# A change to a kernel

A Trainium2 kernel in raw Bass. Each change is traced through the code before it is run; then its result is given, and at the end why.

## The inputs

From the reference program:

~~~python
D_MODEL = 1024
BATCH = 1
SEQ = 512
DEPTH = 2
GRID_W = 64
CTX_LEN = 256
N_EVEN = (DEPTH + 1) // 2
N_ODD = DEPTH // 2
EPS = 1e-6
ML_HEADS = 4
ML_DK = 64
ML_DV = 128
ML_CHUNK = 64
SC_WIDTH = D_MODEL // 2
CONV_K = 3
HYB_SIZES = (ML_HEADS * ML_DK, ML_HEADS * ML_DK, ML_HEADS * ML_DV, ML_HEADS * ML_DV, 4 * ML_HEADS, SC_WIDTH, SC_WIDTH, SC_WIDTH)
HYB_IN = sum(HYB_SIZES)
HYB_OUT = ML_HEADS * ML_DV + SC_WIDTH
ATT_HEADS = 16
KV_HEADS = 4
HEAD_DIM = 64
ATT_IN = (ATT_HEADS + 2 * KV_HEADS) * HEAD_DIM
Q_BLOCK = 128
ROPE_THETA = 10000.0
MLP_HIDDEN = 4 * D_MODEL
D_MIX = D_MODEL
D_POOL = D_MIX // 2
D_SGU = D_MIX // 2
POOL_WINDOWS = (2, 4, 8, 16)
N_POOL_GROUPS = len(POOL_WINDOWS)
POOL_GROUP_DIM = D_POOL // N_POOL_GROUPS
CHUNK = 128
SGU_HEADS = 4
SGU_HEAD_DIM = D_SGU // SGU_HEADS
D_IN = D_POOL + 2 * D_SGU
D_FF = 2816
CONV_WIDTH = 3
N_MOD = 6
DEEPNORM_ALPHA = (2.0 * DEPTH) ** 0.25
DEEPNORM_BETA = (8.0 * DEPTH) ** -0.25
LN_EPS = 1e-5
def setup_inputs(seed=0):
    out = dict(first_inputs(seed))
    for name, value in second_inputs(seed + 1).items():
        if name != "x":
            out[name + "_2"] = value
    return out
def setup_inputs(seed=0):
    import zlib
    import numpy as np
    out = dict(_drawn_inputs(seed))
    spreads = {}
    factors = {'mlstm_norm_g': 4.865, 'q_norm_g': 8.0, 'k_norm_g': 8.0}
    for name, (base, spread) in spreads.items():
        noise = np.random.default_rng([zlib.crc32(name.encode()), seed]).standard_normal(out[name].shape)
        drawn = base * np.exp(spread * noise) if base else spread * noise
        out[name] = __import__('jax').numpy.asarray(drawn.astype(out[name].dtype))
    for name, factor in factors.items():
        out[name] = (out[name] * factor).astype(out[name].dtype)
    return out
~~~

## The kernel

This version passes the check below. Parts that the changes do not touch are left out, as marked.

~~~python
from contextlib import ExitStack
import numpy as np
import concourse.bass as bass
from concourse import mybir
ALU = mybir.AluOpType
ACT = mybir.ActivationFunctionType
AX = mybir.AxisListType
F32 = mybir.dt.float32
F32R = mybir.dt.float32r
P = 128
D = 1024
KD = D // P
NC, NX = 256, 512
NT = NC + NX
TT = NT // P
MH, DK, DV = 4, 64, 128
SCW = 512
HID = 4096
AH, KVH, HD = 16, 4, 64
# ... lines 20 to 26 left out
GW = 36
PADW = NT + 4
N_HYB, N_OUT, N_MLP, N_ATT, N_MIX = 25, 8, 64, 12, 12
# ... lines 30 to 33 left out
T_ATT = T_MLP0 + N_MLP
T_AOUT = T_ATT + N_ATT
T_MLP1 = T_AOUT + N_OUT
T_S = T_MLP1 + N_MLP
# ... lines 38 to 52 left out
C_ID, C_ONE, C_BD, C_ROT, C_MF, C_MB, C_TRI, C_RC = [P * i for i in range(8)]
CON_N = 7 * P + 64
class At:
    def __init__(self, c, i=None, s=0):
        self.c, self.i, self.s = c, i, s
    def __add__(self, n):
        return At(self.c + n, self.i, self.s)
    def __mod__(self, n):
        assert self.i is None or self.s % n == 0
        return self.c % n
    def __floordiv__(self, n):
        assert self.i is None or self.s % n == 0
        return At(self.c // n, self.i, self.s // n)
    def times(self, n):
        return At(self.c * n, self.i, self.s * n)
    def value(self):
        return self.c if self.i is None else self.i * self.s + self.c
    def positive(self):
        assert self.i is None or self.c > 0, "a loop's first wait would be for nothing"
        return self.c > 0
def wait(eng, sem, at):
    if not isinstance(at, At):
        at = At(at)
    if at.positive():
        eng.wait_ge(sem, at.value())
def build(nc, xin, cvec, wstream, adaw, firstw, vecs_d, consts_d, rope_d, poolw_d, sguw_d, rows_d, out):
    ctx = ExitStack()
    with ctx:
        def sb(name, shape, dt=F32, where=ctx):
            return where.enter_context(nc.sbuf_tensor(name, shape, dt))
        def sem(name):
            return ctx.enter_context(nc.semaphore(name))
        X = sb("X", [P, KD, NT])
# ... lines 86 to 92 left out
        VEC = sb("VEC", [P, VEC_N])
        CON = sb("CON", [P, CON_N])
# ... lines 95 to 97 left out
        GAIN = sb("GAIN", [P, 2, 2, 2, KD])
        OFFS = sb("OFFS", [P, 2, KD])
        LNA = sb("LNA", [P, 4, KD])
        SQ = sb("SQ", [P, 2, NT])
        T = sb("T", [P, 2, PADW])
        RS = sb("RS", [P, NT])
        ACOL = sb("ACOL", [P, TT, GW])
        small = sb("small", [P, 56])
        RCOL = small[:, 32:56]
        ident = CON[:, C_ID:C_ID + P]
        ones = CON[:, C_ONE:C_ONE + P]
        blockones = CON[:, C_BD:C_BD + P]
        rotate = CON[:, C_ROT:C_ROT + P]
# ... lines 111 to 127 left out
        DN = sb("DN", [P, 2, TT], where=hyb)
# ... lines 129 to 136 left out
        p1.close()
        p2 = ExitStack()
        mixa = [sb("mixa_hi", [P, 4, NT], F32R, p2), sb("mixa_lo", [P, 4, NT], F32R, p2)]
        mixb = [sb("mixb_hi", [P, 4, NT], F32R, p2), sb("mixb_lo", [P, 4, NT], F32R, p2)]
        p2.close()
        hyb.close()
        MD, PD, KW, HT = X[:, 0, :], X[:, 1, :], (X[:, 2, :], X[:, 3, :]), [X[:, 4 + h, :] for h in range(MH)]
        p4 = ExitStack()
        h1 = [sb("h1_hi", [P, KD, NT], F32R, p4), sb("h1_lo", [P, KD, NT], F32R, p4)]
        hid0 = [sb("hid0_hi", [P, CH, NT], F32R, p4), sb("hid0_lo", [P, CH, NT], F32R, p4)]
        p4.close()
        att = ExitStack()
        AQ = sb("AQ", [P, 8, NX], where=att)
# ... lines 150 to 160 stand in the diff
        PR = sb("PR", [P, 4, NT], where=p6)
        PT = sb("PT", [P, 2, 2 * TT, 2, P], where=p6)
        RZ = sb("RZ", [P, NX], where=p6)
        AO = sb("AO", [P, NX], where=p6)
        NM = sb("NM", [P, 64], where=p6)
        ZS = sb("ZS", [P, 64], where=p6)
        ZR = sb("ZR", [P, 64], where=p6)
        p6.close()
        att.close()
        p7 = ExitStack()
        h3 = [sb("h3_hi", [P, KD, NX], F32R, p7), sb("h3_lo", [P, KD, NX], F32R, p7)]
        hid1 = [sb("hid1_hi", [P, CH, NX], F32R, p7), sb("hid1_lo", [P, CH, NX], F32R, p7)]
# ... lines 173 to 178 left out
        PA = sb("PA", [P, SGH, PAD + NX], where=p9)
        PS = sb("PS", [P, 2, PAD + NX], where=p9)
# ... lines 181 to 193 left out
        B4 = ctx.enter_context(nc.psum_tensor("B4", [P, 1024], F32))
        B6 = ctx.enter_context(nc.psum_tensor("B6", [P, 1024], F32))
        SB = (G[0], G[1], B4)
        def turned_at(n, part):
            return B6[:, 0:NX] if part == 0 else SB[(2 * n + 1) % 3][:, NX * (part - 1):NX * part]
        def ps(bank, a, b):
            return bank[:, NC + a:NC + b]
        first_in = [sem(f"first_in{i}") for i in range(N_FIRST // 3)]
        col_sigmoid, col_silu, first_done = map(sem, ("col_sigmoid", "col_silu", "first_done"))
        w_raw = [sem(f"w_raw{i}") for i in range(4)]
        ada_raw = [sem(f"ada_raw{i}") for i in range(2)]
        const_in, c2_in = map(sem, ("const_in", "c2_in"))
        x_in = [sem(f"x_in{i}") for i in range(2)]
        c_in, small_in, late_in, out_dma = map(sem, ("c_in", "small_in", "late_in", "out_dma"))
        w_hi, w_lo, tile_done = map(sem, ("w_hi", "w_lo", "tile_done"))
        tile_free = [sem(f"tile_free{i}") for i in range(2)]
        ada_used, silu_done, silu_ready = map(sem, ("ada_used", "silu_done", "silu_ready"))
        cb_free, mods, vlink = map(sem, ("cb_free", "mods", "vlink"))
        src_ready, hid_ready = map(sem, ("src_ready", "hid_ready"))
        sq_ready, acc_used, std_ready, rstd_ready, nt_ready, nhi_ready = map(
            sem, ("sq_ready", "acc_used", "std_ready", "rstd_ready", "nt_ready", "nhi_ready"))
        col_done, spread_done, var_ready, ln_f_ready = map(sem, ("col_done", "spread_done", "var_ready", "ln_f_ready"))
        gate_step, turned, turn_used = map(sem, ("gate_step", "turned", "turn_used"))
        x_back = [sem(f"x_back{i}") for i in range(2)]
        cu_done, acol_ps, acol_ready = map(sem, ("cu_done", "acol_ps", "acol_ready"))
        wb_args, wb_ready, bp_ready, qs_clear = map(sem, ("wb_args", "wb_ready", "bp_ready", "qs_clear"))
        k_turned, kw_ready, cloc_done, st_ready = map(sem, ("k_turned", "kw_ready", "cloc_done", "st_ready"))
        m_ps, md_ready, e_ready, d_ready, qs_ready = map(sem, ("m_ps", "md_ready", "e_ready", "d_ready", "qs_ready"))
        sc_done, sh_ready, p_ready, pv_done, den_ready, num_used = map(
            sem, ("sc_done", "sh_ready", "p_ready", "pv_done", "den_ready", "num_used"))
        hsq_ready, hsum_ready, hstd_ready, hrstd_ready, hscaled, ht_turned, so_ready, mix_ready = map(
# ... lines 225 to 232 stand in the diff
        az_ready, az_done, az_used, apv_used = map(sem, ("az_ready", "az_done", "az_used", "apv_used"))
        ln_hi_ready, ln_x_ready, ln_t_ready = map(sem, ("ln_hi_ready", "ln_x_ready", "ln_t_ready"))
        pooled, pool_done, v_turned, v_turn_used = map(sem, ("pooled", "pool_done", "v_turned", "v_turn_used"))
        v_var, v_std, v_normed, tri_ready, gated_ps, gated_ready, mix_hi, gate_hi = map(
            sem, ("v_var", "v_std", "v_normed", "tri_ready", "gated_ps", "gated_ready", "mix_hi", "gate_hi"))
        e_sq, e_acc, e_a_done, e_a_used, e_col, e_var, e_std, e_rstd, e_spread = map(
            sem, ("e_sq", "e_acc", "e_a_done", "e_a_used", "e_col", "e_var", "e_std", "e_rstd", "e_spread"))
        e_t, e_hi, e_src, x_up = map(sem, ("e_t", "e_hi", "e_src", "x_up"))
        ffconv0, ffconv, ffgelu, ffhi = map(sem, ("ffconv0", "ffconv", "ffgelu", "ffhi"))
        FULL, LAT = (0, NT), (NC, NT)
        def parts(rng):
            return [(0, NC), (NC, NT)] if rng == FULL else [(NC, NT)]
# ... lines 245 to 251 left out
        def freed(eng, t):
            wait(eng, tile_free[t % 2], t // 2 + 1)
# ... lines 254 to 260 left out
        def blk(i):
            return slice(P * i, P * (i + 1))
        def place(bank, k, parts_=slice(0, P)):
            at = 512 * (k // 3) + (DV + 1) * (k % 3)
            return bank[parts_, at:at + DV + 1]
# ... lines 266 to 272 left out
        def _(sp):
            sp.dma_start(VEC[:, :], vecs_d).then_inc(small_in, 16)
            for v in range(2):
                sp.dma_start(CB[:, v, :], cvec[v]).then_inc(c_in, 16)
            for n in range(0, N_FIRST, 3):
                sp.dma_start(FIRST[:, n:n + 3, :], firstw[:, n:n + 3, :]).then_inc(first_in[n // 3], 16)
                if n == 0:
                    sp.dma_start(X[:, 0:4, :], xin[:, 0:4, :]).then_inc(x_in[0], 16)
                if n == 3:
                    sp.dma_start(CON[:, :], consts_d).then_inc(const_in, 16)
                    sp.dma_start(X[:, 4:8, :], xin[:, 4:8, :]).then_inc(x_in[1], 16)
            def load(t):
                wait(sp, tile_done, t + -3)
                s = t % 4
                sp.dma_start(Wraw[:, s, :], wstream[bass.ds(t.value(), 1), :, :].rearrange("a p n -> p (a n)")
                             if t.i is not None else wstream[unit(t.c)]).then_inc(w_raw[s], 16)
            def stream(a, b):
                n = (b - a) // 4
                if n > 1:
                    with sp.Fori(0, n) as i:
                        for j in range(4):
                            load(At(a + j, i, 4))
                for u in range(a + (4 * n if n > 1 else 0), b):
                    load(At(u))
            for u in range(4):
                load(At(u))
            for u in range(4, N_HYB + 3):
                load(At(u))
            sp.wait_ge(pv_done, 2 * MH)
            sp.dma_start(X[:, 0:4, :], xin[:, 0:4, :]).then_inc(x_back[0], 16)
            for u in range(N_HYB + 3, T_HOUT + 6):
                load(At(u))
            sp.wait_ge(src_ready, 8 * S_MIX + 8)
            sp.dma_start(X[:, 4:8, :], xin[:, 4:8, :]).then_inc(x_back[1], 16)
# ... lines 307 to 313 stand in the diff
                sp.wait_ge(src_ready, 8 * s_set(l, 0) + 8)
                sp.dma_start(POW[:, :, :], poolw_d[l]).then_inc(late_in, 16)
                sp.dma_start(SW[:, :, :], sguw_d[l]).then_inc(late_in, 16)
                sp.dma_start(ROW[:, :, :], rows_d[l]).then_inc(late_in, 16)
                stream(t0 + 4, t0 + N_S)
            for p in range(2):
                for k in range(KD):
                    sp.wait_ge(ln_x_ready, KD * p + k + 1)
                    sp.dma_start(out[:, k, cols(p)], X[:, k, NC + 256 * p:NC + 256 * (p + 1)]).then_inc(out_dma, 16)
            sp.wait_ge(out_dma, 2 * 16 * KD)
        @block.gpsimd
        def _(pool):
            def load(n):
                wait(pool, ada_used, n + -(N_FIRST + 1))
                pool.dma_start(Araw[:, n % 2, :], adaw[bass.ds(n.value(), 1), :, :].rearrange("a p n -> p (a n)")
                               if n.i is not None else adaw[n.c]).then_inc(ada_raw[n % 2], 16)
            for n in range(2):
                load(At(N_FIRST + n))
            with pool.Fori(0, (2 * ADA - N_FIRST - 2) // 2) as i:
                for j in range(2):
                    load(At(N_FIRST + 2 + j, i, 2))
            pool.wait_ge(cb_free, 1)
            pool.dma_start(CB[:, 0, :], cvec[2]).then_inc(c2_in, 16)
            with pool.Fori(0, ADA) as i:
                for j in range(2):
                    load(At(2 * ADA + j, i, 2))
        @block.tensor
        def _(pe):
            def product(t, src, rng, kt=KD):
                wait(pe, w_lo, t + 1)
                wait(pe, tile_free[t % 2], t // 2)
                s = t % 4
                for a, b in parts(rng):
                    for k in range(kt):
                        hi, lo = src(k)
                        wh, wl = Whi[:, s, k * P:(k + 1) * P], Wlo[:, s, k * P:(k + 1) * P]
                        o = ps(G[t % 2], a, b)
# ... lines 351 to 354 left out
            def first_products(t, src, rng, sem, at, kt=KD, between=None, order=None):
                lag = 3 if rng == FULL else 4
                for n in range(kt + lag):
                    if between is not None:
                        between(n)
                    for e, nth in ((0, n), (1, n - lag)):
# ... lines 361 to 365 left out
                        if nth == 0:
                            wait(pe, w_lo, u + 1)
                            wait(pe, tile_free[u % 2], u // 2)
                        if e == 0:
                            pe.wait_ge(sem, (at + (nth + 1)).value())
                        hi, lo = src(k)
                        wh, wl = Whi[:, s, k * P:(k + 1) * P], Wlo[:, s, k * P:(k + 1) * P]
                        for a, b in parts(rng):
                            o = ps(G[u % 2], a, b)
# ... lines 375 to 438 left out
            def edge_end(e, t0, src, kt):
                for p in range(2):
                    for j in range(4):
                        t = At(t0 + j)
                        if p == 0:
                            wait(pe, w_lo, t + 1)
                            if j < 2:
                                wait(pe, tile_free[t % 2], t // 2)
                            else:
                                pe.wait_ge(e_a_used, 4 * e + j - 1)
                        elif j >= 2:
                            wait(pe, tile_free[t % 2], t // 2)
# ... lines 451 to 457 left out
            def edge_start(e, t0, src, sset):
                for p in range(2):
                    for k in range(KD):
                        for u in range(2):
                            t = At(t0 + u)
                            if k == 0:
# ... lines 464 to 466 left out
                                else:
                                    wait(pe, tile_free[t % 2], t // 2)
# ... lines 469 to 480 left out
            def turn(n, first, count):
                freed(pe, At(5 + n if n < 4 else T_ATT + n - 4))
                wait(pe, turn_used, n)
# ... lines 484 to 521 left out
            def gate_columns():
# ... lines 523 to 527 left out
                for d in range(2):
                    for h in range(MH):
                        sel = ident[0:GW, 32 * d + h:32 * d + h + 1].to_broadcast([GW, P])
                        at = 2 * TT * GW + TT * (MH * d + h)
# ... lines 532 to 544 left out
            def chunk_states(j, d):
                pe.wait_ge(kw_ready, 2 * j + 2)
                pe.wait_ge(turn_used, 2 * j + 2)
# ... lines 548 to 572 left out
            def scores(h):
                kb = DK * (h % 2)
                if h == 0:
                    pe.wait_ge(turn_used, 4)
                else:
                    pe.wait_ge(num_used, 2 * h)
                for i in range(TT):
                    last = pe.matmul(B6[:, NC + P * i:NC + P * (i + 1)], HK[kb:kb + DK, h // 2, blk(i)],
                                     HQ[kb:kb + DK, h // 2, blk(i)], start=True, stop=True)
                last.then_inc(sc_done, 1)
            def numerators(q):
# ... lines 584 to 589 left out
                for i in range(TT):
                    k = WALK[d].index(i)
                    last = pe.matmul(place(B6, i), PD[:, blk(i)], HV[:, i, h, :], start=True, stop=(k == 0))
                    if k > 0:
                        last = pe.matmul(place(B6, i), QS[:, h % 2, blk(i)], ST[:, d, k - 1, :], start=False, stop=True)
                last.then_inc(pv_done, 1)
            def turn_head(h):
                pe.wait_ge(hscaled, h + 1)
                wait(pe, mix_ready, h)
                for i in range(TT):
                    last = pe.transpose(B4[:, NC + P * i:NC + P * (i + 1)], HT[h][:, blk(i)], ident)
                last.then_inc(ht_turned, 1)
            for t in range(2, N_HYB):
                product(At(t), src, FULL)
# ... lines 604 to 624 left out
                if k < 3 or k == 7:
                    return mixa[0][:, min(k, 3), :], mixa[1][:, min(k, 3), :]
                return mixb[0][:, k - 3, :], mixb[1][:, k - 3, :]
            def last_head(n):
                if n == 2:
                    turn_head(MH - 1)
            first_products(At(T_HOUT), mixed, FULL, src_ready, At(8 * S_MIX), between=last_head, order=HOUT_K)
            for m in range(2, KD):
                product(At(T_HOUT + m), mixed, FULL)
            norm_stats(1, FULL)
            mlp(T_MLP0, h1, hid0, FULL, S_N1, H_M0)
            norm_stats(2, FULL)
            src = tiles(h2)
# ... lines 638 to 646 stand in the diff
                for qt in range(4):
                    col = 8 * (n - 2) + 2 * qt
# ... lines 649 to 665 stand in the diff
                    first_products(At(T_ATT), src, FULL, src_ready, At(8 * S_N2))
                elif t > 1:
# ... lines 668 to 683 stand in the diff
                if n == 0:
                    pe.wait_ge(tile_free[0], (T_AOUT + 1) // 2)
                    pe.wait_ge(tile_free[1], T_AOUT // 2)
                if n == 1:
                    pe.wait_ge(qk_std, 3)
                wait(pe, aexp_done, 2 * n - 1)
                wait(pe, at_used_act, 2 * n - 2)
                wait(pe, at_used_dve, n - 1)
                for a, b in ((0, 512), (512, NT)):
                    for e in range(2):
                        kb = HD * e
                        last = pe.matmul(SB[(2 * n + e) % 3][:, a:b], AQ[kb:kb + HD, j, qt * P:(qt + 1) * P],
                                         AK[kb:kb + HD, j // 4, a:b], start=True, stop=True)
                        if b == NT:
                            last.then_inc(as_done, 1)
            def turn_probs(n, part):
                pe.wait_ge(aexp_done, 2 * n + (1 if part == 0 else 2))
                if part == 0:
                    if n == 0:
                        pe.wait_ge(qk_ready, 10)
# ... lines 704 to 706 left out
                for u in range(4):
                    e, i = divmod(4 * part + u, TT)
                    last = pe.transpose(o[:, u * P:(u + 1) * P], PR[:, (2 * n + e) % 4, i * P:(i + 1) * P], ident)
                last.then_inc(at_done, 1)
            def spread_sums(j):
                pe.wait_ge(az_ready, j + 1)
                pe.wait_ge(at_used_act, 2 * min(4 * j + 4, 2 * AH - 1) + 1)
                for qt in range(4):
                    for e in range(2):
                        col = 8 * j + 2 * qt + e
                        last = pe.matmul(B6[HD * e:HD * (e + 1), qt * P:(qt + 1) * P],
                                         ZR[:, col:col + 1].to_broadcast([P, HD]), ident, start=True, stop=True)
                last.then_inc(az_done, 1)
            def attend(r, i):
# ... lines 721 to 726 left out
                for e in range(2):
                    g = 2 * (j // 4) + e
                    last = pe.matmul(B6[HD * e:HD * (e + 1), 512 + 2 * P * half:512 + 2 * P * (half + 1)],
                                     AV[:, i, g * HD:(g + 1) * HD], PT[:, r % 2, TT * e + i, :, :],
# ... lines 731 to 755 left out
            for l in range(2):
                t0 = T_S + l * N_S
                src = latent(hs)
                def pool_product(g):
                    pe.wait_ge(pooled, 4 * l + g + 1)
                    if g == 0:
                        pe.wait_ge(late_in, 16 + 48 * (l + 1))
# ... lines 763 to 819 left out
        def _(act):
# ... lines 821 to 827 left out
            def square(n, k, rng):
# ... lines 829 to 831 left out
                dst = RS if k == 0 else SQ[:, k % 2, :]
                act.activation(dst[:, a:b], X[:, k, a:b], ACT.Square).then_inc(sq_ready, 1)
# ... lines 834 to 838 left out
            def norm(n, rng, par, which):
                deviation(n, rng)
                dst = (h0, h1, h2, h3)[n]
# ... lines 842 to 849 left out
            def mlp(t0, hid, rng, h0_, after, edge=None):
                a0, b0 = rng
                off = 0 if rng == FULL else NC
                def chunk(i, c0, last=False):
                    for j in range(CH):
# ... lines 855 to 858 left out
                        act.activation(T[:, j % 2, a0:b0], g, ACT.Relu).then_inc(tile_free[t % 2], 1)
# ... lines 860 to 878 left out
            def edge_square(e, p, k):
# ... lines 880 to 884 left out
                dst = RS[:, c] if k == 0 else SQ[:, k % 2, c]
                act.activation(dst, X[:, k, NC + c.start:NC + c.stop], ACT.Square).then_inc(e_sq, 1)
# ... lines 887 to 938 left out
            def ln_upper(e):
                l, which = divmod(e - 1, 2)
                def upper(p, k):
                    act.wait_ge(e_t, 16 * e + 8 * p + k + 1)
                    scale, bias = GAIN[:, l, 1, which, k:k + 1], OFFS[:, which, k:k + 1]
                    x = X[:, k, NC + 256 * p:NC + 256 * (p + 1)]
                    act.activation(hs[0][:, k, cols(p)], x, ACT.Identity, scale=scale, bias=bias).then_inc(e_hi, 1)
# ... lines 946 to 950 left out
                    act.activation(SQ[:, k % 2, cols(p)], x, ACT.Identity, scale=scale, bias=bias).then_inc(e_hi, 1)
# ... lines 952 to 964 left out
            for v in range(2):
                act.activation(SQ[:, v, 0:NT], CB[:, v, 0:NT], ACT.Sigmoid).then_inc(silu_done, 1)
# ... lines 967 to 978 left out
            def columns():
# ... lines 980 to 984 left out
                act.activation(STAB[:, :, :], B4[:, TT * GW:2 * TT * GW].rearrange("p (i g) -> p i g", g=GW), ACT.Exp,
                               scale=-1.0).then_inc(acol_ready, 1)
            def keep_scores(h):
# ... lines 988 to 990 left out
                act.activation(SH[:, :], ps(B6, 0, NT), ACT.Copy, scale=DK ** -0.5).then_inc(sh_ready, 1)
# ... lines 992 to 1009 left out
            def forward_part(q):
                act.wait_ge(den_ready, q + 1)
                for i in range(TT):
                    last = act.activation(HT[q // 2][:, blk(i)], place(B6, i)[:, 0:DV], ACT.Copy,
                                          scale=DN[:, 0, i:i + 1])
                last.then_inc(num_used, 1)
            def head_square(h):
                act.wait_ge(num_used, 2 * h + 2)
                wait(act, hsum_ready, h)
                act.activation(RS[:, :], HT[h], ACT.Square).then_inc(hsq_ready, 1)
# ... lines 1020 to 1023 left out
            for t in range(N_HYB):
                evac(At(t))
                g = ps(G[t % 2], a, b)
                if t == 0:
# ... lines 1028 to 1030 left out
                    act.activation(rows[1][0:GW, :], g[64:64 + GW, :], ACT.Identity,
                                   bias=VEC[64:64 + GW, gb:gb + 1]).then_inc(tile_free[0], 1)
                    act.wait_ge(tile_free[0], 1)
                    act.activation(rows[2][0:GW, :], rows[1][0:GW, :], ACT.Abs).then_inc(gate_step, 1)
                    act.wait_ge(gate_step, 2)
                    act.activation(rows[2][0:GW, :], rows[2][0:GW, :], ACT.Exp, scale=-1.0).then_inc(gate_step, 1)
                    act.wait_ge(gate_step, 3)
                    act.activation(rows[2][0:GW, :], rows[2][0:GW, :], ACT.Ln, bias=1.0).then_inc(gate_step, 1)
                elif t < 3:
                    act.activation(HQ[:, t - 1, :], g, ACT.Copy).then_inc(tile_free[t % 2], 1)
                elif t < 5:
                    act.activation(HK[:, t - 3, :], g, ACT.Copy).then_inc(tile_free[t % 2], 1)
                elif t < 9:
                    n = t - 5
                    wait(act, turned, n - 1)
                    act.activation(T[:, n % 2, 0:NT], g, ACT.Copy).then_inc(tile_free[t % 2], 1)
                elif t < 17 and t % 2 == 1:
                    n = (t - 9) // 2
                    wait(act, cu_done, n - 1)
                    act.activation(SQ[:, n % 2, 0:NT], g, ACT.Copy).then_inc(tile_free[1], 1)
                elif t >= 21:
# ... lines 1052 to 1054 left out
                    act.activation(SQ[:, h % 2, 0:NT], g, ACT.Sigmoid).then_inc(tile_free[t % 2], 1)
# ... lines 1056 to 1077 left out
            for m in range(KD):
                split_hi(At(T_HOUT + m + 2))
                if m:
                    freed(act, At(T_HOUT + m - 1))
                    square(1, m - 1, FULL)
            freed(act, At(T_HOUT + KD - 1))
            square(1, KD - 1, FULL)
            norm(1, FULL, 0, 1)
            def last_chunk(k):
                square(2, k, FULL)
# ... lines 1088 to 1092 left out
            mlp(T_MLP0, hid0, FULL, H_M0, last_chunk)
            act.wait_ge(mods, 3)
            norm(2, FULL, 1, 0)
            for t in range(N_ATT):
                evac(At(T_ATT + t))
                g = G[(T_ATT + t) % 2]
                if t < 2:
                    n = 4 + t
                    wait(act, turned, n - 1)
                    act.activation(T[:, n % 2, 0:NT], ps(g, 0, NT), ACT.Copy).then_inc(
                        tile_free[(T_ATT + t) % 2], 1)
                else:
                    n = t - 2
                    a, b = FULL if t < 4 else LAT
                    if n < 2:
                        act.wait_ge(turned, 6)
                    elif n < 4:
                        wait(act, qk_n, n - 1)
                    else:
                        wait(act, qk_ready, n - 1)
                    if n < 2:
                        act.activation(T[:, n % 2, a:b], ps(g, a, b), ACT.Copy).then_inc(
                            tile_free[(T_ATT + t) % 2], 1)
                        freed(act, At(T_ATT + t))
                        wait(act, qk_stat, n - 1)
                        act.activation(SQ[:, n % 2, a:b], T[:, n % 2, a:b], ACT.Square).then_inc(qk_sq, 1)
                    else:
                        wait(act, qk_stat, n - 1)
                        act.activation(SQ[:, n % 2, a:b], ps(g, a, b), ACT.Square).then_inc(qk_sq, 1)
                        act.wait_ge(qg_ready, 1)
# ... lines 1123 to 1132 stand in the diff
                           bias=VEC[:, VEC_AT["eps"]:VEC_AT["eps"] + 1]).then_inc(qk_std, 1)
            def weigh(e):
                act.wait_ge(amax_ready, e + 1)
                if e >= 4:
                    n = (e - 4) // 2
                    act.wait_ge(at_done, 3 * n + 2 + e % 2)
                act.activation(PR[:, e % 4, :], SB[e % 3][:, 0:NT], ACT.Exp, bias=NM[:, e:e + 1],
                               scale=QR[:, e:e + 1], accum_out=ZS[:, e:e + 1]).then_inc(aexp_done, 1)
            def keep_sums(j):
                act.wait_ge(az_done, j + 1)
                wait(act, apv_used, j)
                act.activation(RZ[:, :], B6[:, 0:NX], ACT.Copy).then_inc(az_used, 1)
            def attended_upper(j):
# ... lines 1146 to 1167 left out
            def enter(k):
                if k == 0:
                    act.wait_ge(mods, 4)
                act.activation(T[:, k % 2, 0:NX], X[:, k, NC:NT], ACT.Identity, scale=GAIN[:, 0, 0, 0, k:k + 1],
                               bias=MOD[:, 0, 0, k:k + 1]).then_inc(ln_f_ready, 1)
                act.activation(hs[0][:, k, :], X[:, k, NC:NT], ACT.Identity, scale=GAIN[:, 0, 0, 0, k:k + 1],
                               bias=MOD[:, 0, 0, k:k + 1]).then_inc(ln_hi_ready, 1)
            mlp(T_MLP1, hid1, LAT, H_M1, enter, edge=0)
            for l in range(2):
                t0 = T_S + l * N_S
                def pooled_upper(g):
                    act.wait_ge(pool_done, 4 * l + g + 1)
                    pscale = VEC_AT["pool_scale"] + 4 * l + g
                    act.activation(ms[0][:, g, :], B6[:, 512 * (g % 2):512 * (g % 2) + NX], ACT.Copy,
                                   scale=VEC[:, pscale:pscale + 1]).then_inc(mix_hi, 1)
# ... lines 1183 to 1185 left out
                for t in range(N_MIX):
                    evac(At(t0 + t))
                    g = half(G[(t0 + t) % 2]) if l == 1 and t < 2 else ps(G[(t0 + t) % 2], NC, NT)
                    free = tile_free[(t0 + t) % 2]
# ... lines 1190 to 1197 left out
                    if t == 5:
                        act.wait_ge(v_var, l + 1)
                        act.activation(small[:, 24:28], small[:, 16:24].rearrange("p (c s) -> p c s", s=2)[:, :, 1],
                                       ACT.Sqrt, bias=VEC[:, VEC_AT["ln_eps"]:VEC_AT["ln_eps"] + 1]).then_inc(v_std, 1)
# ... lines 1202 to 1211 left out
                for c0, n_up in ((0, CH), (1, CH), (2, NF - 2 * CH)):
                    for j in range(n_up):
# ... lines 1214 to 1217 left out
                        act.activation(GP[:, j % 2, 2:2 + NX], g, ACT.Copy).then_inc(tile_free[t % 2], 1)
# ... lines 1219 to 1224 left out
                        act.activation(hid2[0][:, j, :], SQ[:, j % 2, 0:NX], ACT.Copy).then_inc(ffhi, 1)
# ... lines 1226 to 1231 left out
        def _(dve):
            links = [0]
            def link(ins):
                links[0] += 1
                ins.then_inc(vlink, 1)
                dve.wait_ge(vlink, links[0])
# ... lines 1238 to 1254 left out
            def vec(name, n=0, w=1):
                return VEC[:, VEC_AT[name] + n:VEC_AT[name] + n + w]
# ... lines 1257 to 1266 left out
            def add_squares(n, k, rng, total=False):
# ... lines 1268 to 1274 left out
                dve.tensor_tensor(RS[:, a:b], RS[:, a:b], SQ[:, k % 2, a:b], ALU.add).then_inc(acc_used, 1)
            def norm(n, rng, par, which):
                off = 0 if n < 3 else NC
                dst = (h0, h1, h2, h3)[n]
                c0, c1 = rng[0] // P, rng[1] // P
                dve.wait_ge(std_ready, n + 1)
                dve.reciprocal(RCOL[:, c0:c1], RCOL[:, c0:c1]).then_inc(rstd_ready, 1)
# ... lines 1282 to 1303 left out
            def add_residual(t, m, rng, par, gate):
# ... lines 1305 to 1310 left out
                last.then_inc(tile_free[t % 2], 1)
# ... lines 1312 to 1351 left out
            def edge(e, t0, gate, middle, shift, lower, more=True):
                l = max(e - 1, 0) // 2
                def add(p, k):
# ... lines 1355 to 1364 left out
                    dve.tensor_tensor(RS[:, c], RS[:, c], SQ[:, k % 2, c], ALU.add).then_inc(e_acc, 1)
# ... lines 1366 to 1376 left out
                def moments(p):
# ... lines 1378 to 1390 left out
                    else:
                        dve.reciprocal(rc(0), rc(0)).then_inc(e_rstd, 1)
                for m in range(4):
# ... lines 1394 to 1397 left out
                    dve.scalar_tensor_tensor(out=X[:, m, NC:NT], in0=ps(G[t % 2], NC, NT), scalar=gate(m),
                                             in1=X[:, m, NC:NT], op0=ALU.mult, op1=ALU.add).then_inc(tile_free[t % 2], 1)
# ... lines 1400 to 1477 left out
            for v in range(2):
                dve.wait_ge(silu_done, 2 * v + 2)
                dve.tensor_tensor(CB[:, v, 0:NT], CB[:, v, 0:NT], SQ[:, v, 0:NT], ALU.mult).then_inc(silu_ready, 1)
# ... lines 1481 to 1617 left out
            for t in range(N_HYB):
# ... lines 1619 to 1632 left out
                if 6 <= t < 10:
                    n = t - 6
                    dve.wait_ge(turned, n + 1)
                    dve.tensor_copy(HV[:, :, n, 0:DV],
                                    B6[:, 0:NT].rearrange("p (i c) -> p i c", c=P)).then_inc(turn_used, 1)
# ... lines 1638 to 1642 left out
                if 9 <= t < 17 and t % 2 == 0:
# ... lines 1644 to 1649 left out
                    dve.tensor_tensor(T[:, 0, 1:1 + NC], SQ[:, j % 2, 0:NC], ps(g, 0, NC), ALU.mult)
                    link(dve.tensor_tensor(T[:, 0, 3 + NC:3 + NT], SQ[:, j % 2, NC:NT], ps(g, NC, NT), ALU.mult))
                    dve.sem_inc(tile_free[t % 2], 1)
                    dve.sem_inc(cu_done, 1)
                    y = CY[:, j, 1:771]
                    link(dve.tensor_scalar(y, T[:, 0, 0:770], vec("conv_w", j), None, ALU.mult))
                    for k in (1, 2):
                        link(dve.scalar_tensor_tensor(out=y, in0=T[:, 0, k:k + 770], scalar=vec("conv_w", 4 * k + j),
                                                      in1=y, op0=ALU.mult, op1=ALU.add))
                if 17 <= t < 21:
                    j = t - 17
                    dve.wait_ge(tile_done, t + 1)
                    dve.tensor_tensor(CY[:, j, 1:1 + NC], CY[:, j, 1:1 + NC], ps(g, 0, NC), ALU.mult)
                    link(dve.tensor_tensor(CY[:, j, 3 + NC:3 + NT], CY[:, j, 3 + NC:3 + NT], ps(g, NC, NT), ALU.mult))
                    dve.sem_inc(tile_free[t % 2], 1)
# ... lines 1665 to 1694 left out
            for m in range(KD):
                if m % 4 == 0:
                    dve.wait_ge(x_back[m // 4], 16)
                add_residual(At(T_HOUT + m), m, FULL, 0, 2)
                if m:
                    add_squares(1, m - 1, FULL)
            add_squares(1, KD - 1, FULL)
            norm(1, FULL, 0, 1)
            def next_mods(m):
                if m == 5:
                    dve.wait_ge(ada_used, 2 * ADA - N_FIRST)
                    dve.sem_inc(cb_free, 1)
                    add_bias(1, 1, 2, 0, ADA)
                    gains(1, 1, 0, 2)
                    gains(1, 1, 1, 2)
                    dve.sem_inc(mods, 1)
            mlp(T_MLP0, hid0, FULL, H_M0, 0, 1, 1, 2, next_mods, lambda k: add_squares(2, k, FULL))
            dve.wait_ge(silu_done, 6)
            dve.tensor_tensor(CB[:, 0, 0:NT], CB[:, 0, 0:NT], T[:, 0, 0:NT], ALU.mult).then_inc(silu_ready, 1)
# ... lines 1714 to 1737 stand in the diff
                if 1 <= t < 3:
                    n = 4 + t - 1
# ... lines 1740 to 1758 stand in the diff
                link(dve.tensor_reduce(NM[:, e:e + 1], SB[e % 3][:, 0:NT], AX.X, ALU.max, negate=True))
                dve.tensor_tensor(NM[:, e:e + 1], NM[:, e:e + 1], QR[:, e:e + 1], ALU.mult).then_inc(amax_ready, 1)
            def invert_sums(j):
                dve.wait_ge(aexp_done, 8 * j + 8)
                dve.reciprocal(ZR[:, 8 * j:8 * j + 8], ZS[:, 8 * j:8 * j + 8]).then_inc(az_ready, 1)
            def attended(j):
                dve.wait_ge(apv_done, 2 * j + 2)
                dve.wait_ge(az_used, j + 1)
                wait(dve, src_ready, 8 * S_AO + j)
                wait(dve, ao_hi_ready, j)
                dve.tensor_tensor(AO[:, :], B6[:, NX:2 * NX], RZ[:, :], ALU.mult).then_inc(apv_used, 1)
            def attended_lower(j):
                dve.wait_ge(ao_hi_ready, j + 1)
                dve.tensor_tensor(ao[1][:, j, :], AO[:, :], ao[0][:, j, :].bitcast(F32),
# ... lines 1773 to 1778 stand in the diff
                    top(2 * n + 3)
                if n % 2 == 0:
                    wait(dve, apv_done, n // 2 - 1)
                dve.wait_ge(at_done, 3 * n + 3)
                dve.tensor_copy(PT[:, n // 2 % 2, 8:12, n % 2, :],
                                turned_at(n, 2).rearrange("p (i t) -> p i t", t=P)).then_inc(at_used_dve, 1)
                if n % 4 == 3:
                    invert_sums(n // 4)
                if n % 4 == 1 and n > 4:
                    attended(n // 4 - 1)
                if n % 4 == 2 and n > 4:
                    attended_lower(n // 4 - 1)
# ... lines 1791 to 1797 left out
            def fold_norm(n, lng, lnb, ln, nxt, which):
                if nxt is not None:
                    scale1, shift = GAIN[:, nxt, 0, which, :], MOD[:, nxt, 0, 24 * which:24 * which + 8]
                    link(dve.tensor_tensor(GAIN[:, n // 2, 1, n % 2, :], scale1, vec(lng, 8 * ln, 8), ALU.mult))
                    link(dve.tensor_tensor(OFFS[:, n % 2, :], scale1, vec(lnb, 8 * ln, 8), ALU.mult))
                    link(dve.tensor_tensor(OFFS[:, n % 2, :], OFFS[:, n % 2, :], shift, ALU.add))
                f = ALPHA if nxt is not None else 1.0
                link(dve.tensor_scalar(LNA[:, 0, :], vec(lng, 8 * ln, 8), f, None, ALU.mult))
                link(dve.tensor_scalar(LNA[:, 1, :], vec(lnb, 8 * ln, 8), f, None, ALU.mult))
            def enter(k):
# ... lines 1808 to 1811 left out
                dve.tensor_scalar(X[:, k, NC:NT], X[:, k, NC:NT], ALPHA, None, ALU.mult)
# ... lines 1813 to 1822 left out
            for l in range(2):
                t0 = T_S + l * N_S
                def pool_tokens(g, w):
                    freed(dve, At(t0 + 4 + g))
                    src_ = PA[:, g, :]
                    for e in range(g + 1):
                        link(dve.tensor_tensor(PS[:, e % 2, PAD:], src_[:, PAD:], src_[:, PAD - 2 ** e:PAD + NX - 2 ** e],
                                               ALU.add))
                        src_ = PS[:, e % 2, :]
# ... lines 1832 to 1834 left out
                    link(dve.scalar_tensor_tensor(out=po, in0=src_[:, PAD:], scalar=1.0 / w, in1=PA[:, g, PAD:],
                                                  op0=ALU.mult, op1=ALU.subtract))
                    link(dve.tensor_tensor(small[:, 0:16], src_[:, PAD:PAD + 16], CON[:, C_RC + 16 * g:C_RC + 16 * (g + 1)],
                                           ALU.mult))
                    dve.tensor_tensor(po[:, 0:16], small[:, 0:16], PA[:, g, PAD:PAD + 16], ALU.subtract).then_inc(pooled, 1)
                def pooled_lower(g):
                    dve.wait_ge(mix_hi, 4 * l + g + 1)
                    dve.scalar_tensor_tensor(out=ms[1][:, g, :], in0=B6[:, 512 * (g % 2):512 * (g % 2) + NX],
                                             scalar=vec("pool_scale", 4 * l + g), in1=ms[0][:, g, :].bitcast(F32),
# ... lines 1844 to 1860 left out
                for t in range(N_MIX):
                    split_lo(At(t0 + t + 2))
                    if t == 0:
# ... lines 1864 to 1866 left out
                        dve.wait_ge(late_in, 16 + 48 * (l + 1))
# ... lines 1868 to 1870 left out
                    if 1 <= t < 5:
                        n = 4 * l + t - 1
                        dve.wait_ge(v_turned, n + 1)
                        dve.tensor_copy(VT[:, :, (t - 1) * P:t * P],
                                        B6[:, 0:NX].rearrange("p (i c) -> p i c", c=P)).then_inc(v_turn_used, 1)
# ... lines 1876 to 1929 left out
                for c0, n_up in ((0, CH), (1, CH), (2, NF - 2 * CH)):
                    for j in range(n_up):
# ... lines 1932 to 1957 left out
                        dve.tensor_tensor(SQ[:, j % 2, 0:NX], T[:, j % 2, 0:NX],
                                          half(g) if c0 == 0 and j == 0 else ps(g, NC, NT),
                                          ALU.mult).then_inc(tile_free[(t + 1) % 2], 1)
# ... lines 1961 to 1964 left out
                    if c0 < 2:
                        for m in range(KD):
# ... lines 1967 to 1971 left out
                            dve.scalar_tensor_tensor(out=X[:, m, NC:NT], in0=ps(G[t % 2], NC, NT),
                                                     scalar=MOD[:, l, 0, 40 + m:41 + m], in1=X[:, m, NC:NT],
                                                     op0=ALU.mult, op1=ALU.add).then_inc(tile_free[t % 2], 1)
# ... lines 1975 to 1987 left out
def pack(x):
# ... lines 1989 to 2003 left out
    at = np.cumsum([0, 256, 256, 512, 512, 16, 512, 512, 512])
# ... lines 2005 to 2090 left out
~~~

## The check

Each version is built for the chip and then run in the instruction-level simulator with its race detector on. The run must end, and the outputs must be finite and agree with the reference within bounds. A version can fail by a data race, a semaphore race, a deadlock, NaN or inf, wrong values, a read of memory that it has not written, or a refusal by the build. The simulator fills memory that was never written with NaN and refuses most reads of bytes that still belong to an earlier tile.

## Change 1, to the kernel above

~~~diff
--- before.py
+++ after.py
@@ -150,11 +150,13 @@
         AK = sb("AK", [P, 2, NT], where=att)
         AV = sb("AV", [P, TT, KVH * HD], where=att)
         QR = sb("QR", [P, 64], where=att)
+        KR = sb("KR", [P, 2, 2 * TT], where=att)
         p5 = ExitStack()
         h2 = [sb("h2_hi", [P, KD, NT], F32R, p5), sb("h2_lo", [P, KD, NT], F32R, p5)]
         ROPE = sb("ROPE", [P, 2, NX], where=p5)
         QN = sb("QN", [P, 2, NT], where=p5)
         RT = sb("RT", [P, NX], where=p5)
+        SWAP = sb("SWAP", [P, 2, NX], where=p5)
         p5.close()
         p6 = ExitStack()
         ao = [sb("ao_hi", [P, KD, NX], F32R, p6), sb("ao_lo", [P, KD, NX], F32R, p6)]
@@ -225,8 +227,10 @@
             sem, ("hsq_ready", "hsum_ready", "hstd_ready", "hrstd_ready", "hscaled", "ht_turned", "so_ready", "mix_ready"))
         chi_ready, hhi_ready = map(sem, ("chi_ready", "hhi_ready"))
         hsq2_ready, hidhi_ready = map(sem, ("hsq2_ready", "hidhi_ready"))
-        qk_sq, qk_stat, qk_std, qk_n, rot_done, qk_ready, qr_ready, qg_ready = map(
-            sem, ("qk_sq", "qk_stat", "qk_std", "qk_n", "rot_done", "qk_ready", "qr_ready", "qg_ready"))
+        qk_sq, qk_stat, qk_std, qk_n, qk_ready, qr_ready, qg_ready, kr_ready, k_spread_done = map(
+            sem, ("qk_sq", "qk_stat", "qk_std", "qk_n", "qk_ready", "qr_ready", "qg_ready", "kr_ready",
+                  "k_spread_done"))
+        swapped = [sem(f"swapped{i}") for i in range(2)]
         as_done, amax_ready, aexp_done, at_done, at_used_act, at_used_dve, apv_done, ao_hi_ready = map(
             sem, ("as_done", "amax_ready", "aexp_done", "at_done", "at_used_act", "at_used_dve", "apv_done",
                   "ao_hi_ready"))
@@ -307,7 +311,20 @@
             stream(T_HOUT + 6, T_ATT + 4)
             sp.wait_ge(src_ready, 8 * S_N2 + 1)
             sp.dma_start(ROPE[:, :, :], rope_d).then_inc(late_in, 16)
-            stream(T_ATT + 4, T_S)
+            def swap_halves(n):
+                if n < 2:
+                    sp.wait_ge(qk_n, n + 1)
+                else:
+                    sp.wait_ge(tile_free[(T_ATT + 2 + n) % 2], (T_ATT + 2 + n) // 2 + 1)
+                wait(sp, qk_ready, n - 1)
+                x_ = (QN if n < 2 else T)[:, n % 2, NC:NT]
+                for g in range(0, P, 16):
+                    sp.dma_start(SWAP[g:g + 16, n % 2, :], x_[g ^ 16:(g ^ 16) + 16, :]).then_inc(swapped[n % 2], 16)
+            for t in range(4, N_ATT + 3):
+                load(At(T_ATT + t))
+                for n in {7: (0,), 8: (1, 2), 9: (3, 4)}.get(t, (t - 5,) if t > 9 else ()):
+                    swap_halves(n)
+            stream(T_ATT + N_ATT + 3, T_S)
             for l in range(2):
                 t0 = T_S + l * N_S
                 stream(t0, t0 + 4)
@@ -638,9 +655,21 @@
             def k_stats(n):
                 pe.wait_ge(qk_sq, n + 1)
                 wait(pe, qk_std, n)
-                for a, b in parts(FULL):
-                    last = pe.matmul(ps(B4, a, b), blockones, SQ[:, n % 2, a:b], start=True, stop=True)
+                for i in range(TT):
+                    at = 64 + 2 * TT * n + 2 * i
+                    last = pe.matmul(B4[:, at:at + 2], SQ[:, n % 2, blk(i)], blockones[:, 0:P:HD], start=True, stop=True)
                 last.then_inc(qk_stat, 1)
+            def k_spread(n):
+                pe.wait_ge(kr_ready, n + 1)
+                if n == 0:
+                    pe.wait_ge(turn_used, 6)
+                wait(pe, qk_n, n)
+                for i in range(TT):
+                    for e in range(2):
+                        last = pe.matmul(ps(B6, i * P, (i + 1) * P)[HD * e:HD * (e + 1), :],
+                                         KR[:, n, 2 * i + e:2 * i + e + 1].to_broadcast([P, HD]), ident, start=True,
+                                         stop=True)
+                last.then_inc(k_spread_done, 1)
             def q_stats(n):
                 pe.wait_ge(qk_sq, n + 1)
                 pe.wait_ge(qk_std, 2)
@@ -649,17 +678,6 @@
                     last = pe.matmul(B4[:, col:col + 2], SQ[:, n % 2, NC + qt * P:NC + (qt + 1) * P],
                                      blockones[:, 0:P:HD], start=True, stop=True)
                 last.then_inc(qk_stat, 1)
-            def qk_rotate(n):
-                if n < 2:
-                    pe.wait_ge(qk_n, n + 1)
-                else:
-                    freed(pe, At(T_ATT + 2 + n))
-                wait(pe, qk_ready, n - 1)
-                if n == 0:
-                    pe.wait_ge(turn_used, 6)
-                src_ = QN if n < 2 else T
-                pe.matmul(B6[:, NX * (n % 2):NX * (n % 2 + 1)], rotate, src_[:, n % 2, NC:NT], start=True,
-                          stop=True).then_inc(rot_done, 1)
             for t in range(N_ATT):
                 rng = FULL if t < 4 else LAT
                 if t == 0:
@@ -668,16 +686,13 @@
                     product(At(T_ATT + t), src, rng)
                 if 1 <= t < 3:
                     turn(4 + t - 1, 0, TT)
+                if 4 <= t < 6:
+                    k_spread(t - 4)
                 if 3 <= t < 5:
                     k_stats(t - 3)
                 if t >= 5:
                     q_stats(t - 3)
-                if 4 <= t < 6:
-                    qk_rotate(t - 4)
-                if t >= 5:
-                    qk_rotate(t - 3)
             q_stats(9)
-            qk_rotate(9)
             def scores_of(n):
                 j, qt = n // 4, n % 4
                 pe.wait_ge(qk_ready, j + 3)
@@ -1123,10 +1138,9 @@
                         act.activation(T[:, n % 2, a:b], ps(g, a, b), ACT.Copy, scale=small[:, 0:1]).then_inc(
                             tile_free[(T_ATT + t) % 2], 1)
                     if 1 <= n < 3:
-                        a, b = FULL
                         act.wait_ge(qk_stat, n)
-                        wait(act, qk_n, n - 1)
-                        act.activation(RS[:, a:b], ps(B4, a, b), ACT.Sqrt, scale=1.0 / HD,
+                        at = 64 + 2 * TT * (n - 1)
+                        act.activation(KR[:, n - 1, :], B4[:, at:at + 2 * TT], ACT.Sqrt, scale=1.0 / HD,
                                        bias=VEC[:, VEC_AT["eps"]:VEC_AT["eps"] + 1]).then_inc(qk_std, 1)
             act.wait_ge(qk_stat, 10)
             act.activation(QR[:, :], B4[:, 0:64], ACT.Sqrt, scale=1.0 / HD,
@@ -1714,24 +1728,31 @@
             dve.tensor_tensor(CB[:, 0, NT:D], CB[:, 0, NT:D], T[:, 1, 0:D - NT], ALU.mult).then_inc(silu_ready, 1)
             dve.wait_ge(silu_ready, 6)
             norm(2, FULL, 1, 0)
+            def k_invert(n):
+                dve.wait_ge(qk_std, n + 1)
+                dve.reciprocal(KR[:, n, :], KR[:, n, :]).then_inc(kr_ready, 1)
             def k_finish(n):
-                dve.wait_ge(qk_std, n + 1)
-                link(dve.reciprocal(RS[:, :], RS[:, :]))
-                dve.scalar_tensor_tensor(out=QN[:, n, :], in0=T[:, n, 0:NT], scalar=vec("k_g"), in1=RS[:, :],
-                                         op0=ALU.mult, op1=ALU.mult).then_inc(qk_n, 1)
-                dve.wait_ge(qk_n, n + 1)
-                dve.tensor_copy(AK[:, n, 0:NC], QN[:, n, 0:NC])
+                dve.wait_ge(k_spread_done, n + 1)
+                for dst, a, b in ((AK[:, n, 0:NC], 0, NC), (QN[:, n, NC:NT], NC, NT)):
+                    last = dve.scalar_tensor_tensor(out=dst, in0=T[:, n, a:b], scalar=vec("k_g"), in1=ps(B6, a, b),
+                                                    op0=ALU.mult, op1=ALU.mult)
+                last.then_inc(qk_n, 1)
             def qk_turn(n):
                 wait(dve, qk_ready, n)
                 if n < 2:
                     dst, x_ = AK[:, n, NC:NT], QN[:, n, NC:NT]
+                    dve.wait_ge(qk_n, n + 1)
                 else:
                     dst, x_ = AQ[:, n - 2, :], T[:, n % 2, NC:NT]
                     freed(dve, At(T_ATT + 2 + n))
                 link(dve.tensor_tensor(RT[:, :], x_, ROPE[:, 0, :], ALU.mult))
-                dve.wait_ge(rot_done, n + 1)
-                link(dve.tensor_tensor(dst, B6[:, NX * (n % 2):NX * (n % 2 + 1)], ROPE[:, 1, :], ALU.mult))
+                dve.wait_ge(swapped[n % 2], 128 * (n // 2 + 1))
+                link(dve.tensor_tensor(dst, SWAP[:, n % 2, :], ROPE[:, 1, :], ALU.mult))
                 dve.tensor_tensor(dst, dst, RT[:, :], ALU.add).then_inc(qk_ready, 1)
+            def signed_sine():
+                dve.wait_ge(late_in, 16)
+                link(dve.tensor_reduce(small[:, 1:2], rotate, AX.X, ALU.add, negate=True))
+                link(dve.tensor_scalar(ROPE[:, 1, :], ROPE[:, 1, :], small[:, 1:2], None, ALU.mult))
             dve.tensor_scalar(small[:, 0:1], vec("q_g"), HD ** -0.5, None, ALU.mult).then_inc(qg_ready, 1)
             for t in range(N_ATT):
                 split_lo(At(T_ATT + t + 2))
@@ -1740,19 +1761,19 @@
                     dve.wait_ge(turned, n + 1)
                     dve.tensor_copy(AV[:, :, (n - 4) * P:(n - 3) * P],
                                     B6[:, 0:NT].rearrange("p (i c) -> p i c", c=P)).then_inc(turn_used, 1)
-                if t == 4:
-                    dve.wait_ge(late_in, 16)
+                if t == 2:
+                    signed_sine()
+                if 4 <= t < 6:
+                    k_finish(t - 4)
                 if 3 <= t < 5:
-                    if t == 4:
-                        qk_turn(0)
-                    k_finish(t - 3)
-                if t == 5:
-                    qk_turn(1)
-                if t >= 5:
-                    qk_turn(t - 3)
+                    k_invert(t - 3)
+                if t in (5, 6):
+                    qk_turn(t - 5)
+                if t >= 6:
+                    qk_turn(t - 4)
+            qk_turn(8)
             dve.wait_ge(qk_std, 3)
             dve.reciprocal(QR[:, :], QR[:, :]).then_inc(qr_ready, 1)
-            qk_turn(9)
             dve.wait_ge(qr_ready, 1)
             def top(e):
                 dve.wait_ge(as_done, e + 1)
@@ -1773,6 +1794,7 @@
                                   ALU.subtract).then_inc(src_ready, 1)
             top(0)
             top(1)
+            qk_turn(9)
             for n in range(2 * AH):
                 if n + 1 < 2 * AH:
                     top(2 * n + 2)
~~~

### Trace

**Step 1. The hunks, in order.**
- Allocation: `KR` [P,2,12] fp32 (96 bytes) joins `att`; `SWAP` [P,2,512] fp32 (4096 bytes) ends `p5`.
- Semaphores: `rot_done` goes; `kr_ready`, `k_spread_done` and `swapped[0..1]` come.
- SP: loads T_ATT+4..T_ATT+14 become static, with `swap_halves(n)` DMAs among them.
- PE: `k_stats` now writes `B4[:, 64:88]`; `k_spread` writes `B6[:, 256:1024]`; `qk_rotate` goes.
- ACT: the square root writes `KR` instead of `RS`.
- DVE: `k_invert`, a new `k_finish`, `qk_turn` reading `SWAP`, `signed_sine`, a new order, and `qk_turn(9)` after `top(1)`.

**Step 2. Space and overlays.** `att` holds 16384+6144+6144+256+96 = 29024 bytes. `p5` holds 49152+4096+6144+2048+4096 = 65536; `p6` holds 32768+12288+24576+2048+2048+768 = 74496. `p5` therefore stays below `p6`, and the peak of this overlay grows only 96 bytes. The grand total is partly left out.
The `p5` offsets are ROPE 49152, QN 53248, RT 59392, SWAP 61440. In `p6`, PR is 32768..45056, PT 45056..69632 and NM starts at 73728. PT thus covers ROPE, RT and SWAP, which matters in step 8.

**Step 3. Statistics for k.** `pe.matmul(B4[:, at:at + 2], SQ[:, n % 2, blk(i)], blockones[:, 0:P:HD]` gives out[token, e], the sum over head e's channels. For n=0 `at` runs 64,66..74; for n=1, 76..86. `q_stats` uses 0..63, so columns are disjoint, and no group accumulates across instructions.
Could PE write B4's first bank while ACT reads it? `k_stats(1)` has `wait(pe, qk_std, n)`, so ACT has finished pair 0. `q_stats(2)` has `pe.wait_ge(qk_std, 2)`, so pair 1 is finished. ACT's last read follows `qk_stat` 10. By the Trainium skill's PSUM page the bank is what must be guarded, and these waits guard it.

**Step 4. Spread and finish.** `KR[:, n, 2*i+e:2*i+e+1].to_broadcast([P, HD])` against `ident` gives out[m, token] = KR[token] on 64 partitions at `HD*e`. Outputs are 128 columns from 256+128i: i=0,1 lie in the first bank, i=2..5 in the second, none crossing column 512. `k_finish` reads `ps(B6, a, b)` with the same token offset. Each instruction has one PSUM tensor and one SBUF tensor, which is legal for DVE.
`KR` is written by ACT (`qk_std`), inverted by DVE (`kr_ready`), then read by PE. Is B6 free? `pe.wait_ge(turn_used, 6)` covers the AV copies; `wait(pe, qk_n, n)` makes spread 1 follow finish 0. The increment sits on the later of two DVE instructions, a strict FIFO engine. `QN` loses columns 0:256, yet both remaining readers use `NC:NT`.

**Step 5. Swap arithmetic.** Removed: out[m] = sum over p of rotate[p,m]·x[p]. Now: x[m^16] times signed sine. The blocks of `rotate` are built in left-out lines; with pairs 16 apart, the first half needs −1 and the second +1. `tensor_reduce(... rotate, AX.X, ALU.add, negate=True)` yields minus the row sum, and for an antisymmetric matrix that is the column sum, the required sign. Eight DMAs (g = 0,16..112) cover all 128 partitions, exchanging 0↔16, 32↔48 and so on. The distance of 16 itself is not provable from printed lines; 64-wide heads with two grid axes of 32 are consistent with it.
ROPE is scaled once, at t==2, after `late_in` 16, with both operations linked before any `qk_turn`. CON's load is ordered through PE's use of `ident` and `turned`. `small[:, 1:2]` is separate from `small[:, 0:1]`, which ACT reads.

**Step 6. Counting `swapped`.** Eight DMAs at 16 make 128 per swap; swap n is waited at `128 * (n // 2 + 1)`: 128 for n=0, 384 for n=4, 640 for n=9. The DMA page warns about two batches sharing a semaphore. Can n and n+2 be in flight together? Swap n needs `qk_ready` ≥ n−1, meaning `qk_turn(n-2)` has finished, itself after the full count. So no partial mixing, and SWAP's slot is also no longer being read.
Sources: for n<2, `qk_n` n+1 follows QN's write. For n≥2, `tile_free` of tile T_ATT+2+n is incremented by ACT's copy into T. ACT rewrites T at n≥4 after `qk_ready` n−1, hence after `qk_turn(n-2)` and that DMA. At n=2,3 it waits `qk_n` n−1, after `k_finish` read T.

**Step 7. Does the static load order deadlock?**
- t=4..7 load freely. Swap 0 needs `qk_n` 1: DVE t=4, after `split_lo` of tile 6 (loaded). PE t=4 runs product 4, `k_spread(0)`, `k_stats(1)`; `kr_ready` 1 came from DVE t=3 and ACT t=3. ACT t=4 waits `qk_n` 1, which DVE gives before `k_invert(1)`. No cycle.
- Load 8, then swap 1 needs `qk_n` 2: DVE t=5 after tile 7. Swap 2 needs `qk_ready` 1 from `qk_turn(0)` in that same trip, whose DMA is already issued.
- Load 9, then swaps 3 and 4. Swap 4 needs tile 6 freed by ACT, needing `qk_ready` 3, from `qk_turn(2)` at DVE t=6; that requires tile 8 and swaps 1 and 2, all earlier on SP.
- Middle, t=11: load 11, swap 6 needs ACT t=8, needing `qk_turn(4)` at DVE t=8, whose tile 10 is loaded.
- Last: t=14 loads T_ATT+14, swap 9 needs ACT t=11, needing `qk_ready` 8 from `qk_turn(7)` at DVE t=11, which needs tile 13 and swap 7, both earlier on SP.
The remaining `stream` spans 69 tiles: 17 trips of 4 and one static, with `t % 4` valid.

**Step 8. The moved `qk_turn(9)`.** Does `top(0)` need it? `scores_of(0)` waits `qk_ready` 3 and freed tiles through T_AOUT−1; ACT's tile 11 needs only `qk_ready` 8. QR needs `qk_std` 3. So `top(0)` and `top(1)` proceed, and both belong to n=0.
Could ACT overwrite ROPE, RT or SWAP meanwhile? `weigh(0)` and `weigh(1)` write PR bytes 32768..38912, old h2 bytes that PE has finished with. PT is written only after `at_done`, and `turn_probs(0, 0)` holds `pe.wait_ge(qk_ready, 10)`. That wait also keeps B6 in order.

**Step 9. Forecast.** No fault follows from the printed lines. The riskiest access is `qk_turn(9)` reading SWAP and ROPE beneath PT, closed by `pe.wait_ge(qk_ready, 10)`. What remains open is the hidden layout of `rotate` and the total space. The expectation is a pass.

Verdict before the run: it passes the check (chance of passing: 86 in 100).

### Result

The version passed the check. It also gave the right result on a Trainium2 chip.

## Why change 1 passed

A near version failed with a semaphore race:

~~~text
SemaphoreRace: DVE (I-16276) waits for semaphore $187 swapped >= 128, which can be met by SP (I-186) (incremented it to 16), SP (I-187) (incremented it to 32), SP (I-188) (incremented it to 48), SP (I-189) (incremented it to 64), SP (I-190) (incremented it to 80), SP (I-191) (incremented it to 96), SP (I-192) (incremented it to 112), SP (I-193) (incremented it to 128) and also by SP (I-188) (incremented it to 48), SP (I-189) (incremented it to 64), SP (I-190) (incremented it to 80), SP (I-191) (incremented it to 96), SP (I-192) (incremented it to 112), SP (I-193) (incremented it to 128), SP (I-197) (incremented it to 144), SP (I-198) (incremented it to 160): on hardware the wait may pass aft [cut]
~~~

From that version to this one:

~~~diff
--- before.py
+++ after.py
@@ -228,7 +228,8 @@
         chi_ready, hhi_ready = map(sem, ("chi_ready", "hhi_ready"))
         hsq2_ready, hidhi_ready = map(sem, ("hsq2_ready", "hidhi_ready"))
-        qk_sq, qk_stat, qk_std, qk_n, swapped, qk_ready, qr_ready, qg_ready, kr_ready, k_spread_done = map(
-            sem, ("qk_sq", "qk_stat", "qk_std", "qk_n", "swapped", "qk_ready", "qr_ready", "qg_ready", "kr_ready",
+        qk_sq, qk_stat, qk_std, qk_n, qk_ready, qr_ready, qg_ready, kr_ready, k_spread_done = map(
+            sem, ("qk_sq", "qk_stat", "qk_std", "qk_n", "qk_ready", "qr_ready", "qg_ready", "kr_ready",
                   "k_spread_done"))
+        swapped = [sem(f"swapped{i}") for i in range(2)]
         as_done, amax_ready, aexp_done, at_done, at_used_act, at_used_dve, apv_done, ao_hi_ready = map(
             sem, ("as_done", "amax_ready", "aexp_done", "at_done", "at_used_act", "at_used_dve", "apv_done",
@@ -319,5 +320,5 @@
                 x_ = (QN if n < 2 else T)[:, n % 2, NC:NT]
                 for g in range(0, P, 16):
-                    sp.dma_start(SWAP[g:g + 16, n % 2, :], x_[g ^ 16:(g ^ 16) + 16, :]).then_inc(swapped, 16)
+                    sp.dma_start(SWAP[g:g + 16, n % 2, :], x_[g ^ 16:(g ^ 16) + 16, :]).then_inc(swapped[n % 2], 16)
             for t in range(4, N_ATT + 3):
                 load(At(T_ATT + t))
@@ -1746,5 +1747,5 @@
                     freed(dve, At(T_ATT + 2 + n))
                 link(dve.tensor_tensor(RT[:, :], x_, ROPE[:, 0, :], ALU.mult))
-                dve.wait_ge(swapped, 128 * (n + 1))
+                dve.wait_ge(swapped[n % 2], 128 * (n // 2 + 1))
                 link(dve.tensor_tensor(dst, SWAP[:, n % 2, :], ROPE[:, 1, :], ALU.mult))
                 dve.tensor_tensor(dst, dst, RT[:, :], ALU.add).then_inc(qk_ready, 1)
~~~

The easiest place to break is the count behind `dve.wait_ge(swapped[n % 2], 128 * (n // 2 + 1))`. One swap is eight DMAs of 16, so 128. The DMA skill page gives the deciding rule: with two DMAs in flight on one semaphore, the later one's early engine completions can fill the earlier one's count.

The near version used one `swapped`. For n=1 `wait(sp, qk_ready, n - 1)` asks for nothing, so swap 1 needs only `qk_n` 2 and may start while swap 0 is in flight. The message shows it: the wait for 128 can be met by I-186 to I-193, or without I-186 and I-187 but with I-197 and I-198, which raise the count to 144 and 160. Swap 0 accounts for 128, so these two are swap 1's first DMAs. DVE could then read `SWAP` slot 0 before all of it landed.

Here neighbouring swaps use different semaphores. Swaps n and n+2 share one, but swap n+2 waits for `qk_ready` n+1, which `qk_turn(n)` raises after its own full wait. So every increment counted belongs to a finished batch or the awaited one, and the slot of `SWAP` has been read. The version also gave the right result on the chip.

The trace in hindsight. Step 6 decided it: it recounted 128, 384 and 640 for n = 0, 4 and 9, asked whether swaps n and n+2 can overlap on one semaphore, and closed that with `qk_ready` n−1. That is the hazard of the near version's message, there between swaps 0 and 1. Step 9 named `qk_turn(9)` beneath `PT` as the riskiest access; `pe.wait_ge(qk_ready, 10)` does close it, though the near run failed at the count. Step 5 could only infer the 16-channel pairing, since the lines that build `rotate` are left out, and step 2 lacked the full space total; the pass settles both doubts.

To carry over. Where a change moves data by batches of DMAs counted on a semaphore, and a wait asks for the count through one batch rather than the total of all of them, check that no later batch on the same semaphore can be issued before the earlier batch's full count has been reached; two alternating semaphores suffice only if batch n+2 is ordered after that count.
